# A change to a kernel

A Trainium2 kernel in raw Bass. Each change is traced through the code before it is run; then its result is given, and at the end why.

## The inputs

From the reference program:

~~~python
D_MODEL = 1024
BATCH = 1
SEQ = 256
DEPTH = 1
CTX_LEN = 256
GRID_W = 64
EPS = 1e-6
HG_HEADS = 4
HG_DK = 128
HG_DV = 128
HG_KDIM = HG_HEADS * HG_DK
HG_WIDTH = HG_HEADS * HG_DV
CHUNK = 32
HY_WIDTH = 512
HY_SHORT = 3
HY_EMB = 33
HY_FILTER_HIDDEN = 64
HY_FILTER_SCALE = 0.05
HY_DECAY_TARGET = 1e-2
HY_FAST_PCT = 0.3
HY_SLOW_PCT = 1.5
SPLIT_POINTS = (HG_KDIM, 2 * HG_KDIM, 3 * HG_KDIM, 3 * HG_KDIM + HG_WIDTH,
                3 * HG_KDIM + 2 * HG_WIDTH, 3 * HG_KDIM + 2 * HG_WIDTH + 3 * HY_WIDTH)
IN_WIDTH = 3 * HG_KDIM + 2 * HG_WIDTH + 3 * HY_WIDTH + 2 * D_MODEL
N_GROUPS = 4
EXPERTS_PER_GROUP = 8
TOP_K = 2
D_EXPERT = 512
F32 = jnp.float32
DEPTH_2 = 2
N_RET_HEADS = 4
RET_HEAD_DIM = 128
N_GLA_HEADS = 4
GLA_KEY_DIM = 64
GLA_VAL_DIM = 128
GLA_GATE_RANK = 16
GLA_GATE_NORM = 16.0
D_FF = 4 * D_MODEL
CHUNK_2 = 64
ROPE_BASE = 10000.0
LN2 = 0.6931471805599453
RET_W = N_RET_HEADS * RET_HEAD_DIM
GLA_K = N_GLA_HEADS * GLA_KEY_DIM
MIX_W = RET_W + GLA_V
def setup_inputs(seed=0):
    out = dict(first_inputs(seed))
    for name, value in second_inputs(seed + 1).items():
        if name != "x":
            out[name + "_2"] = value
    return out
def setup_inputs(seed=0):
    import zlib
    import numpy as np
    out = dict(_drawn_inputs(seed))
    spreads = {}
    factors = {'ctx': 8.0,
     'c_ctx': 8.0,
     'ada_b': 3.046,
     'norm1_g': 3.208,
     'hgrn_lb': 4.907,
     'hgrn_norm_g': 6.71,
     'hy_conv_b': 8.0,
     'hy_filt_b1': 3.816,
     'hy_filt_freq1': 5.273,
     'hy_filt_freq2': 6.138,
     'moe_router_g_b': 28.287,
     'moe_router_e_b': 24.729,
     'norm1_g_2': 4.085,
     'gla_gate_b_2': 3.722,
     'gla_norm_g_2': 8.0,
     'norm2_g_2': 4.344,
     'final_g_2': 2.712,
     'norm2_g': 2.979}
    for name, (base, spread) in spreads.items():
        noise = np.random.default_rng([zlib.crc32(name.encode()), seed]).standard_normal(out[name].shape)
        drawn = base * np.exp(spread * noise) if base else spread * noise
        out[name] = jnp.asarray(drawn.astype(out[name].dtype))
    for name, factor in factors.items():
        out[name] = (out[name] * factor).astype(out[name].dtype)
    return out
~~~

## The kernel

This version passes the check below. Parts that the changes do not touch are left out, as marked.

~~~python
from contextlib import ExitStack
import numpy as np
import concourse.bass as bass
from concourse import mybir
F32 = mybir.dt.float32
F32R = mybir.dt.float32r
BF16 = mybir.dt.bfloat16
I32 = mybir.dt.int32
ALU = mybir.AluOpType
ACT = mybir.ActivationFunctionType
AX = mybir.AxisListType
P = 128
D = 1024
KT = D // P
L = 256
TB = L // P
# ... lines 17 to 118 left out
def build(nc, T, out):
    ctx = ExitStack()
    with ctx:
# ... lines 122 to 124 left out
        def S(name):
            if name not in sems:
                sems[name] = ctx.enter_context(nc.semaphore(name))
            return sems[name]
# ... lines 129 to 218 left out
        def _(sp):
# ... lines 220 to 239 left out
            def expert(c, name, e):
# ... lines 241 to 244 left out
                elif c == MRING - 1:
                    sp.wait_ge(S("logits"), TB)
# ... lines 247 to 352 left out
        HB = A(0, 3072).bitcast(BF16).rearrange("p (n b d) -> p n b d", n=3, b=TB)
# ... lines 354 to 356 left out
        LG = A3(3680, TB, NR)
        RKM = A3(3752, TB, NX + 4)
        CMB = A3(3824, TB, NX + 4)
        SELX = A3(3896, TB, NX)
        RT = A(3960, 400)
        SGv = A(4360, 128).bitcast(BF16).rearrange("p (u b c) -> p u b c", u=2, b=TB)
# ... lines 363 to 376 left out
        NAT = A3(12424, TB, D)
        HN = A3(8328, TB, D)
# ... lines 379 to 436 left out
        def phase_end(eng, name, wait=True):
# ... lines 438 to 447 left out
        def _(pe):
# ... lines 449 to 466 left out
            def keep_busy(bank, n):
                for _ in range(n):
                    mm(ps[bank], ident, base[:, 0:512])
# ... lines 470 to 672 left out
                        mm(ps[4 + part], HFW[:, tb, ft * P:(ft + 1) * P], UN[:, tb, :], tb == 0, tb == 1, "u_spec" if part and tb else None)
            ada(GATE_ADA[1], 6, 6, 1, 5)
            for nt in range(2):
                gate_tile(10, nt)
            pe.wait_ge(S("o_inverse"), 1)
            pe.wait_ge(S("tables_in"), 32)
            pe.wait_ge(S("uv_ready"), 1)
            for tb in range(2):
                for c in range(HYT):
                    tr(ps[4 + tb][:, c * P:(c + 1) * P], UV[:, c, tb * P:(tb + 1) * P], "tokens_passed" if c == 3 else None)
            for nt in range(2, 4):
                gate_tile(10, nt)
            chunk_used()
            ada(GATE_ADA[2], 6, 6, 2, 5)
            pe.wait_ge(S("un_ready"), 2)
            spectrum_half(0)
            ada(GATE_ADA[3], 6, 6, 3, 5)
            for nt in range(2):
                gate_tile(11, nt)
            spectrum_half(1)
            for nt in range(2, 4):
                gate_tile(11, nt)
            chunk_used()
            ada(GATE_ADA[4], 6, 6, 4, 5)
            flush()
            pe.wait_ge(S("y_spec"), 2)
            for c in range(HYT):
                for ft in range(4):
                    mm(ps[4 + c // 2][:, (c % 2) * L:(c % 2) * L + L], YF[:, ft, c * P:(c + 1) * P], HINV[:, ft, :], ft == 0, ft == 3,
                       "y_time" if (c, ft) == (3, 3) else None)
            ada_turn(6, 6, 0, 5)
            def merge(nt, side):
                c = slice(nt * P, (nt + 1) * P)
                wl = as_rows(MERGE + side, slot=low)
                high, lower = ((OSh, OSl), (YBh, YBl))[side]
                for k in range(4):
                    wh = MERGEh[side][k // 2].rearrange("p (k n) -> p k n", k=2)
                    mm3(ps[nt % 4][:, side * L:(side + 1) * L], (wh[:, k % 2, c], wl[:, k, c]), (high[:, k, :], lower[:, k, :]),
                        k == 0, k == 3, "merge_mm" if (side, k) == (1, 3) else None)
            pe.wait_ge(S("w_split"), 5 + 1)
            pe.wait_ge(S("tile_free"), tiles[0])
            for nt in range(4):
                merge(nt, 0)
            phase_end(pe, "hyena")
            pe.wait_ge(S("w_split"), 5 + 2)
            for nt in range(KT):
                if nt >= 4:
                    pe.wait_ge(S("merged"), nt - 3)
                    merge(nt, 0)
                merge(nt, 1)
            pe.drain().then_inc(used, 1)
            pe.drain().then_inc(used, 1)
            def merged_out(t, k):
                n = MERGE + 2 + t // 4
                c = slice((t % 4) * P, (t % 4 + 1) * P)
                wh = MERGEh[2 + t // 4][k // 4].rearrange("p (k n) -> p k n", k=4)
                mm3(ps[4 + t % 2][:, 0:L], (wh[:, k % 4, c], as_cols(n, slot=low)[:, k, c]), (MIXh[:, k, :], MIXl[:, k, :]),
                    k == 0, k == KT - 1, "out_mm" if k == KT - 1 else None)
            pe.wait_ge(S("w_split"), 5 + 3)
            for k in range(KT):
                pe.wait_ge(S("merged"), k + 1)
                for t in range(2):
                    merged_out(t, k)
            for t in range(2, KT):
                if t == 4:
                    pe.wait_ge(S("w_split"), 5 + 4)
                pe.wait_ge(S("out_added"), t - 1)
                for k in range(KT):
                    merged_out(t, k)
                if t % 4 == 3:
# ... lines 743 to 749 stand in the diff
                pe.wait_ge(S("normed"), 16 + k + 1)
                for tb in range(TB):
                    tr(ps[2 * tb + k // 4][:, (k % 4) * P:(k % 4 + 1) * P], H[:, k, tb * P:(tb + 1) * P], "tokens_passed" if k % 4 == 3 else None)
                for tb in range(TB):
                    mm(ps[4 + tb][:, 0:NR], H[:, k, tb * P:(tb + 1) * P], WR[:, k, :], k == 0, k == KT - 1, "logits" if k == KT - 1 else None)
            pe.wait_ge(S("selected"), 1)
            pe.wait_ge(S("h_rest"), 4)
            for b in range(4):
                mm(ps[b], SW[:, 0, :], SW[:, 0:4, :], True, False)
            for k in range(KT // 2):
                stat(2, k, L, CSQ)
            pe.wait_ge(S("selected"), 2)
            mm(ps[5][:, 0:NX], SLT, SELX[:, 0, :])
            mm(ps[5][:, NX:2 * NX], ones, SELX[:, 0, :], True, False)
            mm(ps[5][:, NX:2 * NX], SLT, SELX[:, 1, :], False, True)
            mm(ps[5][:, 2 * NX:3 * NX], ones, SELX[:, 0, :], True, False)
            mm(ps[5][:, 2 * NX:3 * NX], ones, SELX[:, 1, :], False, True, inc="ranks")
            for k in range(KT // 2, KT):
                stat(2, k, L, CSQ)
            def gather(buf, bank, inc):
                for k in range(KT):
                    for part in range(3):
                        for tb in range(TB):
                            mm(ps[bank][:, k * CAP:(k + 1) * CAP], HB[:, part, tb, k * P:(k + 1) * P], SGv[:, buf, tb, :],
                               (part, tb) == (0, 0), (part, tb) == (2, 1), inc=inc if (k, part, tb) == (7, 2, 1) else None)
            def rows(e):
                u, cu = e % 2, rows_chunk(e)
                for c in (cu, cu + 1):
                    pe.wait_ge(full[c % MRING], earrived(c))
                up, gate = [eslot(c).rearrange("p (k n) -> p k n", k=KT) for c in (cu, cu + 1)]
                for k in range(KT):
                    mm(ps[4 + u][0:CAP, :], HGs[u][:, k, :], up[:, k, :], k == 0, k == KT - 1)
                    mm(ps[4 + u][CAP:2 * CAP, :], HGs[u][:, k, :], gate[:, k, :], k == 0, k == KT - 1, inc="row_sums" if k == KT - 1 else None)
                chunk_used(2)
            def expert_pair(p):
                for u in range(2):
                    pe.wait_ge(S("rows_out"), 2 * p + u + 1)
                    for nt in range(FT):
                        tr(ps[6 + u][:, nt * P:(nt + 1) * P], UGs[u][:, nt * P:(nt + 1) * P], "gate_up" if nt == FT - 1 else None)
                pe.wait_ge(S("sw_ready"), p + 1)
                if p + 1 < NP:
                    pe.wait_ge(S("hg_ready"), 2 * p + 4)
                for tb in range(TB):
                    tr(ps[5][:, tb * P:(tb + 1) * P], SWv[:, 0, tb, :], "weights_turned" if tb else None)
                if p + 1 < NP:
                    rows(2 * p + 2)
                pe.wait_ge(S("weights_out"), p + 1)
                if p + 1 < NP:
                    rows(2 * p + 3)
                pe.wait_ge(S("hidden"), 2 * p + 2)
                cd = down_chunk(p)
                for c in (cd, cd + 1):
                    pe.wait_ge(full[c % MRING], earrived(c))
                w = [eslot(c).rearrange("p (k n) -> p k n", k=4) for c in (cd, cd + 1)]
                for nb in range(2):
                    s = slice(nb * 512, (nb + 1) * 512)
                    for k in range(FT):
                        for u in range(2):
                            mm(ps[6 + nb][CAP * u:CAP * (u + 1), :], HIDs[u][:, k, :], w[u][:, k, s], k == 0, k == FT - 1,
                               inc="down" if (k, u) == (FT - 1, 1) else None)
                chunk_used(2)
                if p + 2 < NP:
                    pe.wait_ge(S("onehot"), p + 3)
                    for u in range(2):
                        pe.wait_ge(S("rows_out"), 2 * p + 2 + u + 1)
                        gather(u, 4 + u, "gathered")
                for nb in range(2):
                    s = slice(nb * 512, (nb + 1) * 512)
                    pe.wait_ge(S("ys_high"), 2 * p + nb + 1)
                    for tb in range(TB):
                        mm(ps[2 * tb + nb], PICK[:, tb * P:(tb + 1) * P], YSh[:, s], False, False)
# ... lines 821 to 827 stand in the diff
            for u in range(2):
                pe.wait_ge(S("hg_ready"), u + 1)
                rows(u)
            pe.wait_ge(S("onehot"), 2)
            for u in range(2):
                pe.wait_ge(S("rows_out"), u + 1)
                gather(u, 4 + u, "gathered")
            for p in range(NP - 1):
                expert_pair(p)
            pe.wait_ge(S("passes_known"), 1)
            more = pe.value_load(npass[0:1, 0:1])
            expert_pair(NP - 1)
            flush()
            with pe.If(more > 0):
                pe.drain().then_inc(S("over_begun"), 1)
                with pe.Fori(0, more) as q:
                    with pe.Fori(0, NX) as e:
                        g = q * NX + e
                        pe.wait_ge(S("over_onehot"), g + 1)
                        gather(0, 4, "gathered")
                        pe.wait_ge(S("over_gather_out"), g + 1)
                        pe.wait_ge(S("over_in"), g * 48 + 48)
                        for m in range(2):
                            for nt in range(FT):
                                for k in range(KT):
                                    mm(ps[5][:, m * 256 + nt * CAP:m * 256 + (nt + 1) * CAP], as_cols(m)[:, k, nt * P:(nt + 1) * P],
                                       HG[:, k * CAP:(k + 1) * CAP], k == 0, k == KT - 1,
                                       inc="gate_up" if (nt, k, m) == (FT - 1, KT - 1, 1) else None)
                        for tb in range(TB):
                            tr(ps[4][0:CAP, tb * P:(tb + 1) * P], SWv[:, 0, tb, 0:CAP], "over_turned" if tb else None)
                        pe.wait_ge(S("hidden"), NX + g + 1)
                        for nb in range(2):
                            for k in range(FT):
                                mm(ps[6 + nb][0:CAP, :], HID[:, k, :], as_rows(2)[:, k, nb * 512:(nb + 1) * 512], k == 0, k == FT - 1,
                                   inc="down" if (nb, k) == (1, FT - 1) else None)
                        pe.wait_ge(S("over_out"), g + 1)
                        for tb in range(TB):
                            for nb in range(2):
                                mm(ps[2 * tb + nb], SWT[0:CAP, tb * P:(tb + 1) * P], YS[0:CAP, nb * 512:(nb + 1) * 512], False, False,
                                   inc="over_begun" if (tb, nb) == (1, 1) else None)
            pe.drain().then_inc(S("experts_done"), 1)
            for k in range(KT):
                if k % 4 == 0:
                    pe.wait_ge(S("h_natural"), 6 + 2 * (k // 4) + 2)
                for tb in range(TB):
                    tr(ps[4 + k // 2][:, (k % 2) * L + tb * P:(k % 2) * L + (tb + 1) * P], NAT[:, tb, k * P:(k + 1) * P],
                       "tokens_passed" if (k % 2, tb) == (1, 1) else None)
# ... lines 875 to 881 stand in the diff
                mm(ps[5][:, 0:L], ones, H[:, k, 0:L], k == 0, k == KT - 1, "tokens_passed")
            pe.wait_ge(S("phase"), 4 * (PHASES.index("experts") + 1))
            ncall = 4
            for l, first, mlp in ((0, L0, MLP0), (1, L1, MLP1)):
                W = 2 * L if l == 0 else L
                for j in range(7):
                    n = first + 2 * j
                    chunk_in(n + 1)
                    wh, wl = as_cols(n + 1, slot=low), as_cols(n, slot=low)
                    if l and j < 2:
                        wh = NextHigh(j)
                    if j == 0:
                        o = [tile_bank() for nt in range(4)]
                        for k in range(KT):
                            if l:
                                pe.wait_ge(S("normed"), 56 + 2 * (k + 1))
                            else:
                                pe.wait_ge(S("h_split"), 8 + k + 1)
                            for nt in range(4):
                                for w in (wh, wl):
                                    mm(o[nt][:, 0:W], w[:, k, nt * P:(nt + 1) * P], Hh[:, k, 0:W], k == 0 and w is wh, False)
                            if l:
                                pe.wait_ge(S("h_split"), 8 + 16 + k + 1)
                            for nt in range(4):
                                mm(o[nt][:, 0:W], wh[:, k, nt * P:(nt + 1) * P], Hl[:, k, 0:W], False, k == KT - 1,
                                   "tile_done" if k == KT - 1 else None)
                    elif j in (2, 5):
                        for tb in range(4):
                            o = tile_bank()
                            c = slice(tb * P, (tb + 1) * P)
                            for k in range(KT):
                                mm3(o, (Hh[:, k, c], Hl[:, k, c]), (wh[:, k, :], wl[:, k, :]), k == 0, k == KT - 1,
                                    "tile_done" if k == KT - 1 else None)
                    else:
                        for nt in range(4):
                            wide = 2 * L if j == 1 or (j == 4 and nt >= 2) else W
                            o = tile_bank()
                            c = slice(nt * P, (nt + 1) * P)
                            for k in range(KT):
                                mm3(o[:, 0:wide], (wh[:, k, c], wl[:, k, c]), (Hh[:, k, 0:wide], Hl[:, k, 0:wide]), k == 0, k == KT - 1,
                                    "tile_done" if k == KT - 1 else None)
                    chunk_used(2)
                    if j == 2:
                        flush()
                        pe.wait_ge(S("b2_in"), 16 * (4 + 2 * l))
                        pe.wait_ge(S("tile_free"), tiles[0] - 4)
                        if l == 0:
                            pe.wait_ge(S("rms_ready"), 5)
                        for m, M in enumerate((RQ, RK)):
                            for h in range(RT_H):
                                mm(ps[4 + m * 2 + h // 2][:, (h % 2) * L:(h % 2 + 1) * L], PERM, M[:, h, 0:L],
                                   inc="swapped" if h % 2 else None)
                n = first + 14
                chunk_in(n + 1)
                wh, wl = as_cols(n + 1, 32, slot=low), as_cols(n, 32, slot=low)
                o = tile_bank()
                for k in range(KT):
                    mm3(o[0:32, :], (wh[:, k, :], wl[:, k, :]), (Hh[:, k, :], Hl[:, k, :]), k == 0, k == KT - 1,
                        "tile_done" if k == KT - 1 else None)
                chunk_used(2)
                flush()
                phase_end(pe, f"l{l}_in")
                sides = (0, 1) if l == 0 else (0,)
                def keys_turned(h):
                    for tb in range(2):
                        tr(ps[4][:, tb * P:(tb + 1) * P], RK[:, h, L + tb * P:L + (tb + 1) * P], "rk_turned" if tb else None)
                def scores(h, side):
                    for sblk in range(2):
                        mm(ps[6 + side][:, sblk * L:(sblk + 1) * L], RK[:, h, side * L + sblk * P:side * L + (sblk + 1) * P],
                           RQ[:, h, side * L:(side + 1) * L], inc="r_scores" if sblk else None)
# ... lines 952 to 1160 left out
        def _(act):
# ... lines 1162 to 1332 left out
            for i, b in enumerate(TURNED):
                act.wait_ge(S("tokens_passed"), 2 + i + 1)
                A_(by_blocks(HB[:, 0, b // 2, :], b % 2), ps[b][:, :].rearrange("t (p k) -> t k p", k=KT), ACT.Copy).then_inc(S("h_natural"), 1)
            for tb in range(TB):
                act.wait_ge(S("h_rest"), 3 + tb)
                A_(HB[:, 1, tb, :], HN[:, tb, :], ACT.Copy).then_inc(S("h_natural"), 1)
# ... lines 1339 to 1393 left out
            for nb in range(2):
                for tb in range(TB):
                    A_(NAT[:, tb, nb * 512:(nb + 1) * 512], ps[2 * tb + nb][:, :], ACT.Copy).then_inc(S("h_natural"), 1)
# ... lines 1397 to 1550 left out
                            act.wait_ge(used, n - back + 1 + chunks)
                            high_w1(n)
                        if not (l and isinstance(i, int) and u == 0):
                            n, turns, chunks, back = mlp_chunks(l, u, 1, i)
                            act.wait_ge(full[n % RING], arrived(n) + turns)
                            act.wait_ge(used, n - back + 1 + chunks)
                            A_(W2h, slot(n), ACT.Copy).then_inc(S("w_high"), 1)
                        for nt in range(4):
                            n = 32 * l + (i * 2 + u) * 4 + nt + 1
                            act.wait_ge(S("hid_mm"), n)
                            A_(HA[:, nt, 0:W], ps[nt][:, 0:W], ACT.Relu).then_inc(S("hid_relu"), 1)
                            act.wait_ge(S("hid_relu"), n)
                            A_(HAh[:, nt, 0:W], HA[:, nt, 0:W], ACT.Square)
                            A_(HA[:, nt, 0:W], HA[:, nt, 0:W], ACT.Square).then_inc(S("hid_square"), 1)
                        if l == 0 and isinstance(i, int) and u == 0:
                            ada_rows(7, 7, 0, ADA_COLS)
                            act.wait_ge(S("b2_in"), 16 * 5)
                            A_(CSIL, CSIL, ACT.Silu).then_inc(S("silu_c"), 1)
                mlp_pair(0)
                with act.Fori(1, 4) as i:
                    mlp_pair(i)
                tables()
                for k in range(KT):
                    act.wait_ge(S("mlp_bank_free"), 66 * l + 2 + 56 + k + 1)
                    square(k, W).then_inc(S("squares"), 1)
                    if l == 0 and 1 <= k <= 4:
                        c, a = (k - 1) // 2, (k - 1) % 2
                        n = L1 + 2 * c
                        if a == 0:
                            act.wait_ge(full[n % RING], arrived(n))
                        if k == 1:
                            act.wait_ge(used, MLP0 + 28 + 1)
                        A_(NEXTh[k - 1], slot(n)[:, 2048 * a:2048 * (a + 1)], ACT.Copy).then_inc(S("high_copied"), 1)
                if l:
                    mean_root(7, L)
                phase_end(act, f"l{l}_mlp")
        @block.gpsimd
        def _(pool):
            G = nc.gpsimd
            def bring(dst, src, sem):
                pool.dma_start(dst, src).then_inc(S(sem), 16)
            added = [0]
            def add_squares(call, n):
                for k in range(1, KT - 2):
                    pool.wait_ge(S("squares"), 8 * call + k + 1)
                    if added[0]:
                        pool.wait_ge(S("squares_added"), added[0])
                    added[0] += 1
                    G.tensor_tensor(H[:, 0, 0:n], H[:, 0, 0:n], H[:, k, 0:n], ALU.add).then_inc(S("squares_added"), 1)
            tall = lambda a: a.rearrange("(k p) n -> p k n", p=P)
            bring(vecs[:, :], T["vecs"], "vecs_in")
            bring(base[:, :], T["base"], "base_in")
            bring(f_z[0:33, :], T["hy_z"], "filter_in")
            bring(f_w1[0:33, :], T["hy_filt_w1"], "filter_in")
            bring(f_w2[0:64, :], T["hy_filt_w2"], "filter_in")
            bring(f_w3[0:64, :], T["hy_filt_w3"], "filter_in")
            bring(A(15360, 4096), T["hy"], "tables_in")
            bring(X[:, :, 0:L], tall(T["x"]), "x_in")
            bring(A3(0, KT, L), tall(T["pos"]), "x_in")
            bring(X[:, :, L:2 * L], tall(T["ctx"]), "x_in")
            add_squares(0, 2 * L)
            phase_end(pool, "filters")
            pool.wait_ge(S("ada_turned"), 5)
            bring(hmask, T["hg_mask"].rearrange("p (a b) -> p a b", a=2), "x_in")
            phase_end(pool, "projected")
            phase_end(pool, "scan_b")
            bring(A(15360, 2048), T["hy"][:, 0:2048], "tables_in")
            phase_end(pool, "hyena")
            bring(X[:, :, L:2 * L], tall(T["ctx_2"]), "b2_in")
            bring(mtab, T["moe"], "tables_in")
# ... lines 1621 to 1631 stand in the diff
            i.then_inc(S("pool_ready"), 1)
# ... lines 1633 to 1639 stand in the diff
            bring(gmask, T["b2_mask"].rearrange("p (a b) -> p a b", a=2), "b2_in")
            for l in range(LAYERS):
                bring(GUP[0:32, :, :], T["gup"][l].rearrange("d r n -> r d n"), "b2_in")
                if l:
                    phase_end(pool, "l0_mlp")
                    pool.wait_ge(S("tile_done"), 48 + 29 + 8)
                W = 2 * L if l == 0 else L
                def head_args(h):
                    w, q = WD_RQD[l][h]
                    lf, lb_ = lgam[:, h:h + 1], lgam[:, 4 + h:5 + h]
                    c = 3 * (l * RT_H + h)
                    G.tensor_scalar(w, EF, lf, None, ALU.mult)
                    G.tensor_scalar(q, EB, lb_, None, ALU.mult).then_inc(S("r_arg"), 1)
                    pool.wait_ge(S("r_arg"), c + 1)
                    G.tensor_tensor(w, w, q, ALU.add).then_inc(S("r_arg"), 1)
                    pool.wait_ge(S("r_arg"), c + 2)
                    G.tensor_scalar(q[:, 0, :], ROWT[0], lf, None, ALU.mult)
                    G.tensor_scalar(q[:, 1, :], ROWT[1], lb_, None, ALU.mult).then_inc(S("r_arg"), 1)
                pool.wait_ge(S("lgam"), l + 1)
                pool.wait_ge(S("b2_in"), 16 * (4 + 2 * l))
                head_args(0)
                pool.wait_ge(S("h_split"), 16 * (l + 1))
                for h in range(1, 2 + 2 * l):
                    head_args(h)
                phase_end(pool, f"l{l}_in")
                for h in range(2 + 2 * l, RT_H):
                    head_args(h)
                pool.wait_ge(S("r_head"), RT_H * l + 4)
                G.memset(GSC[0], 0.0).then_inc(S("gsc_clear"), 1)
                pool.wait_ge(S("y_ready"), 10 * l + 4)
                G.memset(GSC[1], 0.0).then_inc(S("gsc_clear"), 1)
                phase_end(pool, f"l{l}_att")
                def low_w1(i, u, halves=range(2)):
                    n = mlp_chunks(l, u, 0, i)[0]
                    for a in halves:
                        s = slice(2048 * a, 2048 * (a + 1))
                        pool.wait_ge(S("w_high"), 24 * l + (i * 2 + u) * 3 + a + 1)
                        G.tensor_tensor(low(n)[:, s], slot(n)[:, s], W1h[:, s].bitcast(F32), ALU.subtract).then_inc(S("w1_split"), 1)
                pool.wait_ge(S("y_ready"), 10 * l + KT + 2)
                low_w1(0, 0, range(2 - l))
                add_squares(4 + 2 * l, W)
                phase_end(pool, f"l{l}_out")
                if l == 0:
                    bring(CSIL, T["c_all_2"].rearrange("p (a d) -> p a d", a=2), "b2_in")
                def mlp_pair(i):
                    for u in range(2):
                        j = i * 2 + u
                        if not (isinstance(i, int) and u == 0):
                            low_w1(i, u)
                        for nt in range(4):
                            pool.wait_ge(S("hid_square"), 32 * l + j * 4 + nt + 1)
                            G.tensor_tensor(HAl[:, nt, 0:W], HA[:, nt, 0:W], HAh[:, nt, 0:W].bitcast(F32), ALU.subtract)\
                                .then_inc(S("hid_out"), 1)
                mlp_pair(0)
                with pool.Fori(1, 4) as i:
                    mlp_pair(i)
                add_squares(5 + 2 * l, W)
                if l:
                    phase_end(pool, "l1_mlp")
        @block.vector
        def _(dve):
            V = nc.vector
            own = [0]
            lows = [0]
            def link(ins):
                own[0] += 1
                ins.then_inc(S("dve_own"), 1)
                dve.wait_ge(S("dve_own"), own[0])
            def bc(ap, shape):
                return ap.broadcast_to(shape)
            def take_chunk(b, g, bank, c0, V=1, ncols=512):
# ... lines 1711 to 1727 left out
            def low_half(b, which, k, s, high=Hh):
# ... lines 1729 to 1731 left out
                return V.scalar_tensor_tensor(Hl[:, k, c], H[:, k, c], mod[:, b, 24 * which + k, s:s + 1], high[:, k, c].bitcast(F32),
                                              ALU.add, ALU.subtract)
# ... lines 1734 to 1755 left out
            V.tensor_tensor(lbc[:, 8:16], vec("lb", 0, 8), lbc[:, 0:8], ALU.subtract)
            V.tensor_tensor(lbc[:, 16:24], vec("lb", 8, 8), lbc[:, 0:8], ALU.subtract).then_inc(S("lb_arg"), 1)
            TWO_PI, ROUND = 2 * np.pi, 12582912.0
            HI = 6.28125
            for i in range(2):
# ... lines 1761 to 1767 left out
                link(V.tensor_scalar(k, k, ROUND, None, ALU.subtract))
# ... lines 1769 to 1783 left out
            def split_first(j):
# ... lines 1785 to 1787 left out
                V.tensor_tensor(low(n), slot(n), W0h[j % 2].bitcast(F32), ALU.subtract).then_inc(S("w_split"), 1)
            def first_low(a):
# ... lines 1790 to 1792 left out
                V.tensor_tensor(low(n)[:, s], slot(n)[:, s], W0h[0][:, s].bitcast(F32), ALU.subtract).then_inc(S("w_split"), 1)
# ... lines 1794 to 1805 left out
            def scan_prep(d):
# ... lines 1807 to 1819 left out
                V.tensor_tensor(KM[d], KM[d], LC[d], ALU.subtract).then_inc(S("ctx_arg"), 1)
                v = lambda a: a.rearrange("p h (c k) -> p h c k", k=HG_C)
                mid, end = (16, 31) if d == 0 else (15, 0)
                for h in range(HG_H):
# ... lines 1824 to 1826 left out
                    V.tensor_tensor(QM[d][:, h, :].rearrange("p (c k) -> p c k", k=HG_C), B, m, ALU.subtract)
                    i = V.tensor_tensor(QD[d][:, h, :].rearrange("p (c k) -> p c k", k=HG_C), e, B, ALU.subtract)
# ... lines 1829 to 1885 left out
            V.tensor_tensor(OSl, OS, OSh.bitcast(F32), ALU.subtract)
            def merge_low(m, a):
                c = slice(2048 * a, 2048 * (a + 1))
                dve.wait_ge(S("high_copied"), 2 + 2 * m + a + 1)
                i = V.tensor_tensor(low(MERGE + m)[:, c], slot(MERGE + m)[:, c], MERGEh[m][a].bitcast(F32), ALU.subtract)
                if a:
                    i.then_inc(S("w_split"), 1)
            for f in range(2):
# ... lines 1894 to 1899 left out
                V.tensor_tensor(YF[:, f, :], YF[:, f, :], UT[:, 0, :], ALU.subtract)
# ... lines 1901 to 1914 left out
            V.tensor_tensor(YBl, YB, YBh.bitcast(F32), ALU.subtract)
            phase_end(dve, "hyena")
            merge_low(2, 0)
            for nt in range(KT):
# ... lines 1919 to 1924 left out
                V.tensor_tensor(MIXl[:, nt, :], MIX[:, nt, :], MIXh[:, nt, :].bitcast(F32), ALU.subtract).then_inc(S("merged"), 1)
                if nt == 4:
                    merge_low(2, 1)
            merge_low(3, 0)
            take_chunk(1, 6, 6, 28, 5)
            dve.wait_ge(S("ada_out"), 2 + 7)
            gains(0, (1,))
            gains(1)
            V.tensor_tensor(gsc[:, 1, 0, :, 0], gsc[:, 1, 0, :, 0], vec("fin", 0, 8), ALU.mult)
            link(V.tensor_tensor(lbc[:, 0:8], vec("fin", 0, 8), vec("fin", 0, 8), ALU.mult))
            V.tensor_scalar(lbc[:, 0:8], lbc[:, 0:8], EPS, None, ALU.add)
            for t in range(KT):
                dve.wait_ge(S("out_mm"), t + 1)
                V.scalar_tensor_tensor(X[:, t, 0:L], ps[4 + t % 2][:, 0:L], mod[:, 0, 16 + t, 0:1], X[:, t, 0:L],
                                       ALU.mult, ALU.add).then_inc(S("out_added"), 1)
                if t == 1:
                    merge_low(3, 1)
            phase_end(dve, "merged")
            norm(1, 0, 1, (0,), False)
            V.memset(SW, 0.0).then_inc(S("selected"), 1)
            V.memset(RKM[:, :, NX:NX + 4], -1.0)
            V.memset(CMB[:, :, NX:NX + 4], 0.0)
            for i, b in enumerate(TURNED):
                dve.wait_ge(S("h_natural"), i + 1)
                V.tensor_tensor(by_blocks(HN[:, b // 2, :], b % 2), ps[b][:, :].rearrange("t (p k) -> t k p", k=KT),
                                by_blocks(HB[:, 0, b // 2, :], b % 2), ALU.subtract).then_inc(S("h_rest"), 1)
            for tb in range(TB):
                dve.wait_ge(S("logits"), tb + 1)
                i = V.tensor_tensor(LG[:, tb, :], ps[4 + tb][:, 0:NR], vec("rbias", 0, NR), ALU.add)
            link(i)
            def r3(off, n):
                return RT[:, off:off + 2 * n].rearrange("p (a b) -> p a b", a=2)
            def onehot_of_max(x, n, mx, cum, oh):
                link(V.tensor_reduce(mx, x, AX.X, ALU.max))
                link(V.tensor_tensor(oh, x, bc(mx, [P, TB, n]), ALU.is_equal))
                for b in range(TB):
                    i = V.tensor_tensor_scan(cum[:, b, :], bc(ones[:, 0:1], [P, n]), oh[:, b, :], 0.0, ALU.mult, ALU.add)
                link(i)
                link(V.scalar_tensor_tensor(oh, cum, 1.0, oh, ALU.is_equal, ALU.mult))
            gm, gcum, goh = r3(0, 1), r3(24, 4), r3(32, 4)
            gl_ = LG[:, :, 0:NG]
            onehot_of_max(gl_, NG, gm, gcum, goh)
            V.tensor_tensor(r3(16, 4), gl_, bc(gm, [P, TB, NG]), ALU.subtract).then_inc(S("rt_arg"), 1)
            prod = RT[:, 48:112].rearrange("p (b g e) -> p b g e", b=TB, g=NG)
            for b in range(TB):
                i = V.tensor_tensor(prod[:, b], LG[:, b, NG:NR].rearrange("p (g e) -> p g e", g=NG),
                                    bc(goh[:, b, :].unsqueeze(2), [P, NG, NE]), ALU.mult)
            link(i)
            el = r3(112, NE)
            for b in range(TB):
                i = V.tensor_reduce(el[:, b, :], prod[:, b].rearrange("p g e -> p e g"), AX.X, ALU.add)
            link(i)
            m1, c1, o1 = r3(128, 1), r3(130, NE), r3(146, NE)
            m2, c2, o2, el2 = r3(162, 1), r3(164, NE), r3(180, NE), r3(220, NE)
            onehot_of_max(el, NE, m1, c1, o1)
            link(V.scalar_tensor_tensor(el2, o1, -1e30, el, ALU.mult, ALU.add))
            onehot_of_max(el2, NE, m2, c2, o2)
            ex = r3(200, 1)
            V.tensor_tensor(ex, m2, m1, ALU.subtract).then_inc(S("rt_arg"), 1)
            dve.wait_ge(S("rt_exp"), 2)
            zs, one_e, w1, w2 = r3(240, 1), r3(242, 1), r3(244, 1), r3(246, 1)
            V.tensor_reduce(zs, r3(16, 4), AX.X, ALU.add)
            link(V.tensor_scalar(one_e, ex, 1.0, None, ALU.add))
            link(V.tensor_tensor(zs, zs, one_e, ALU.mult))
            link(V.reciprocal(w1, zs))
            link(V.tensor_tensor(w2, w1, ex, ALU.mult))
            s8, c8, t8 = r3(250, NE), r3(266, NE), r3(282, NE)
            V.tensor_tensor(s8, o1, o2, ALU.add)
            V.tensor_tensor(c8, o1, bc(w1, [P, TB, NE]), ALU.mult)
            link(V.tensor_tensor(t8, o2, bc(w2, [P, TB, NE]), ALU.mult))
            link(V.tensor_tensor(c8, c8, t8, ALU.add))
            for b in range(TB):
                ohb = bc(goh[:, b, :].unsqueeze(2), [P, NG, NE])
# ... lines 1998 to 2003 stand in the diff
            link(V.tensor_scalar(RKM[:, :, 0:NX], RKM[:, :, 0:NX], -1.0, None, ALU.add))
            cnt, over = RT[0:1, 300:301], RT[0:1, 301:304]
            link(V.tensor_reduce(cnt, ps[5][0:1, 2 * NX:3 * NX], AX.X, ALU.max))
            for k in range(3):
                i = V.tensor_scalar(over[:, k:k + 1], cnt, float(CAP * (k + 1)), None, ALU.is_gt)
            link(i)
            link(V.tensor_reduce(RT[0:1, 304:305], over, AX.X, ALU.add))
            V.tensor_copy(npass[0:1, 0:1], RT[0:1, 304:305]).then_inc(S("passes_known"), 1)
            def onehot(e, buf):
                for tb in range(TB):
                    i = V.tensor_scalar(SGv[:, buf, tb, :], IOTA[:, 0:CAP], RKM[:, tb, bass.ds(e, 1)], None, ALU.is_equal)
                return i
            def weighted(e, buf, sem):
                for tb in range(TB):
                    i = V.tensor_scalar(SWv[:, buf, tb, :], IOTA, RKM[:, tb, bass.ds(e, 1)], CMB[:, tb, bass.ds(e, 1)],
                                        ALU.is_equal, ALU.mult)
                i.then_inc(S(sem), 1)
            def onehots(p):
                for u in range(2):
                    i = onehot(2 * p + u, u)
                i.then_inc(S("onehot"), 1)
            def pair_weights(p):
                for u in range(2):
                    for tb in range(TB):
                        i = V.tensor_scalar(SWv[:, 0, tb, u * CAP:(u + 1) * CAP], IOTA[:, 0:CAP], RKM[:, tb, 2 * p + u:2 * p + u + 1],
                                            CMB[:, tb, 2 * p + u:2 * p + u + 1], ALU.is_equal, ALU.mult)
                i.then_inc(S("sw_ready"), 1)
            def expert_pair(p):
                for u in range(2):
                    dve.wait_ge(S("silu"), 2 * p + u + 1)
                    V.tensor_tensor(HIDs[u], SILs[u], ps[6 + u][:, :].rearrange("p (a b) -> p a b", a=FT)[:, :, 0:CAP], ALU.mult)\
                        .then_inc(S("hidden"), 1)
                dve.wait_ge(S("weights_turned"), p + 1)
                V.tensor_scalar(PICK, ps[5][:, 0:L], 0.0, None, ALU.is_gt)
                V.tensor_reduce(WSL, ps[5][:, 0:L], AX.X, ALU.add).then_inc(S("weights_out"), 1)
                if p + 1 < NP:
                    pair_weights(p + 1)
                if p + 2 < NP:
                    dve.wait_ge(S("gathered"), 2 * p + 4)
                    onehots(p + 2)
                for nb in range(2):
                    s = slice(nb * 512, (nb + 1) * 512)
                    dve.wait_ge(S("ys_high"), 2 * p + nb + 1)
                    V.scalar_tensor_tensor(YSl[:, s], ps[6 + nb][:, :], WSL, YSh[:, s].bitcast(F32), ALU.mult, ALU.subtract)\
                        .then_inc(S("ys_low"), 1)
            onehots(0)
            pair_weights(0)
            dve.wait_ge(S("gathered"), 2)
            onehots(1)
            for p in range(NP - 1):
                expert_pair(p)
            dve.wait_ge(S("passes_known"), 1)
            more = dve.value_load(npass[0:1, 0:1])
            expert_pair(NP - 1)
            with dve.If(more > 0):
                with dve.Fori(0, more) as q:
                    dve.wait_ge(S("over_begun"), q * NX + 1)
                    V.tensor_scalar(RKM, RKM, -float(CAP), None, ALU.add).then_inc(S("over_ranked"), 1)
                    with dve.Fori(0, NX) as e:
                        g = q * NX + e
                        dve.wait_ge(S("over_ranked"), q + 1)
                        dve.wait_ge(S("over_begun"), g + 1)
                        onehot(e, 0)
                        weighted(e, 0, "over_onehot")
                        dve.wait_ge(S("silu"), NX + g + 1)
                        V.tensor_tensor(HID, SIL, ps[5][:, 256:512].rearrange("p (a b) -> p a b", a=FT), ALU.mult).then_inc(S("hidden"), 1)
                        dve.wait_ge(S("over_turned"), g + 1)
                        V.tensor_copy(SWT[0:CAP, :], ps[4][0:CAP, 0:L]).then_inc(S("over_weights"), 1)
            dve.wait_ge(S("experts_done"), 1)
            def split_chunk(n, c=KT * 512):
                dve.wait_ge(full[n % RING], arrived(n))
                dve.wait_ge(used, n + 1 - RING + 1)
                link(V.tensor_copy(low(n + 1)[:, 0:c], slot(n)[:, 0:c]))
                V.tensor_tensor(low(n)[:, 0:c], slot(n)[:, 0:c], low(n + 1)[:, 0:c].bitcast(F32), ALU.subtract)\
# ... lines 2078 to 2105 left out
            for l in range(LAYERS):
                W = 2 * L if l == 0 else L
                first = (L0, L1)[l]
                if l:
# ... lines 2110 to 2112 left out
                    for a in range(2):
                        s = slice(2048 * a, 2048 * (a + 1))
                        dve.wait_ge(S("high_copied"), 12 + 2 + a + 1)
                        i = V.tensor_tensor(low(n)[:, s], slot(n)[:, s], NEXTh[2 + a].bitcast(F32), ALU.subtract)
# ... lines 2117 to 2166 left out
                def gate_sums(d):
                    dve.wait_ge(S("g_soft"), 2 * l + d + 1)
                    link(V.scalar_tensor_tensor(GLg[d], GT1[d], 0.0, GLg[d], ALU.min, ALU.subtract))
# ... lines 2170 to 2175 left out
                def gate_args(d):
                    v = by_chunk(GLg[d])
                    mid, end = (63, 127) if d == 0 else (64, 0)
                    V.tensor_tensor(by_chunk(GT1[d]), v, bc(v[:, :, mid:mid + 1], [P, 8, P]), ALU.subtract)
                    V.tensor_tensor(by_chunk(GKE[d]), bc(v[:, :, end:end + 1], [P, 8, P]), v, ALU.subtract).then_inc(S("g_arg"), 1)
# ... lines 2181 to 2256 left out
                for a in range(2):
                    dve.wait_ge(S("high_copied"), 10 + 6 * l + a + 1)
                    i = V.tensor_tensor(YTl[a][:, :, 0:W], YT[:, 4 * a:4 * a + 4, 0:W], YTh[:, 4 * a:4 * a + 4, 0:W].bitcast(F32), ALU.subtract)
                i.then_inc(S("y_ready"), 1)
                dve.wait_ge(S("y_ready"), 10 * l + KT + 1)
                V.tensor_tensor(low(n), slot(n), WOh.bitcast(F32), ALU.subtract).then_inc(S("y_ready"), 1)
                for t in range(KT):
                    dve.wait_ge(S("w_out_mm"), 8 * l + t + 1)
                    add(t, ps[OUT_BANK[t]], 16).then_inc(S("w_out_added"), 1)
                    if l and t == 1:
                        dve.wait_ge(S("w_high"), 24 + 2)
                        V.tensor_tensor(low(MLP1)[:, 2048:4096], slot(MLP1)[:, 2048:4096], W1h[:, 2048:4096].bitcast(F32), ALU.subtract)\
                            .then_inc(S("w1_split"), 1)
                def low_w2(n, a, b):
                    return V.tensor_tensor(low(n)[:, a:b], slot(n)[:, a:b], W2h[:, a:b].bitcast(F32), ALU.subtract)
# ... lines 2272 to 2279 left out
                def mlp_pair(i):
                    for u in range(2):
# ... lines 2282 to 2292 left out
                        for t in range(KT):
# ... lines 2294 to 2297 left out
                            if l == 0 and closing and t in (2, 3):
# ... lines 2299 to 2301 left out
                                i_ = V.tensor_tensor(low(L1)[:, s], slot(L1)[:, s], NEXTh[a].bitcast(F32), ALU.subtract)
# ... lines 2303 to 2335 left out
    I = {k: np.asarray(v) for k, v in inputs.items()}
# ... lines 2337 to 2384 left out
~~~

## The check

Each version is built for the chip and then run in the instruction-level simulator with its race detector on. The run must end, and the outputs must be finite and agree with the reference within bounds. A version can fail by a data race, a semaphore race, a deadlock, NaN or inf, wrong values, a read of memory that it has not written, or a refusal by the build. The simulator fills memory that was never written with NaN and refuses most reads of bytes that still belong to an earlier tile.

## Change 1, to the kernel above

~~~diff
--- before.py
+++ after.py
@@ -743,7 +743,7 @@
                     chunk_used()
             sums(1, 2, L)
             phase_end(pe, "merged", wait=False)
-            keep_busy(7, 5)
+            keep_busy(7, 2)
             pe.wait_ge(S("phase"), 4 * (PHASES.index("merged") + 1))
             pe.wait_ge(S("tables_in"), 64)
             for k in range(KT):
@@ -821,7 +821,7 @@
                     pe.wait_ge(S("ys_low"), 2 * p + nb + 1)
                     for tb in range(TB):
                         mm(ps[2 * tb + nb], PICK[:, tb * P:(tb + 1) * P], YSl[:, s], False, False)
-            pe.wait_ge(S("pool_ready"), 1)
+            pe.wait_ge(S("h_rest"), 6)
             pe.wait_ge(S("onehot"), 1)
             for u in range(2):
                 gather(u, 4 + u, "gathered")
@@ -875,7 +875,7 @@
             for k in range(KT):
                 pe.wait_ge(S("squares"), 8 * 3 + k + 1)
                 if k == 0:
-                    pe.wait_ge(S("pool_ready"), 2)
+                    pe.wait_ge(S("pool_ready"), 1)
                 mm(ps[1][:, 0:L], FIN2[:, k, :], H[:, k, 0:L], k == 0, k == KT - 1, "sum_ready" if k == KT - 1 else None)
             phase_end(pe, "experts", wait=False)
             for k in range(KT):
@@ -1621,11 +1621,7 @@
             bring(WR, tall(T["wr"]), "tables_in")
             add_squares(1, L)
             phase_end(pool, "merged")
-            for tb in range(TB):
-                pool.wait_ge(S("h_natural"), 4 + tb + 1)
-                i = G.tensor_tensor(HB[:, 2, tb, :], HN[:, tb, :], HB[:, 1, tb, :], ALU.subtract)
-            i.then_inc(S("pool_ready"), 1)
-            pool.wait_ge(S("pool_ready"), 1)
+            pool.wait_ge(S("h_rest"), 6)
             pool.wait_ge(S("sum_ready"), 3)
             for k in range(KT):
                 i = G.tensor_scalar(FIN2[:, k, :], ones, lbc[:, k:k + 1], None, ALU.mult)
@@ -1633,7 +1629,7 @@
             pool.wait_ge(full[L0 % RING], arrived(L0))
             pool.wait_ge(used, freed(L0 + 1))
             G.tensor_copy(low(L0 + 1), slot(L0)).then_inc(S("pool_ready"), 1)
-            pool.wait_ge(S("pool_ready"), 3)
+            pool.wait_ge(S("pool_ready"), 2)
             G.tensor_tensor(low(L0), slot(L0), low(L0 + 1).bitcast(F32), ALU.subtract).then_inc(full[(L0 + 1) % RING], 16)
             phase_end(pool, "experts")
             bring(b2t, T["b2"], "b2_in")
@@ -1998,6 +1994,9 @@
                 V.tensor_tensor(CMB[:, b, 0:NX].rearrange("p (g e) -> p g e", g=NG), bc(c8[:, b:b + 1, :], [P, NG, NE]), ohb, ALU.mult)
                 i = V.tensor_tensor(SELX[:, b, :].rearrange("p (g e) -> p g e", g=NG), bc(s8[:, b:b + 1, :], [P, NG, NE]), ohb, ALU.mult)
             i.then_inc(S("selected"), 1)
+            for tb in range(TB):
+                dve.wait_ge(S("h_natural"), 4 + tb + 1)
+                V.tensor_tensor(HB[:, 2, tb, :], HN[:, tb, :], HB[:, 1, tb, :], ALU.subtract).then_inc(S("h_rest"), 1)
             dve.wait_ge(S("ranks"), 1)
             dve.wait_ge(S("selected"), 2)
             link(V.scalar_tensor_tensor(RKM[:, :, 0:NX], ps[5][:, 0:2 * NX].rearrange("p (a b) -> p a b", a=2), 1.0, SELX, ALU.add, ALU.mult))
~~~

### Trace

1. The hunks in order.
 - PE: `keep_busy(7, 5)` becomes `keep_busy(7, 2)`; bank 7, operands `ident` and `base`.
 - PE: before the first gathers, `pool_ready >= 1` becomes `h_rest >= 6`.
 - PE: before the FIN2 matmuls, `pool_ready >= 2` becomes `>= 1`.
 - Pool: the two subtractions into `HB[:, 2, tb, :]`, their increment and the wait on it go; `pool.wait_ge(S("h_rest"), 6)` comes in.
 - Pool: the wait before the `low(L0)` subtraction goes from `pool_ready >= 3` to `>= 2`.
 - DVE: after `selected` reaches 2, two subtractions write `HB[:, 2, tb, :]`, each after `h_natural >= 4 + tb + 1` and each incrementing `h_rest`.

2. `keep_busy`. It issues n matmuls `mm(ps[bank], ident, base[:, 0:512])`, a result nobody is shown reading. Dropping three shortens PE time only, unless something counts them. `mm` has an optional `inc`, not passed here. The next line waits for `phase` at 4 * (index + 1), a semaphore order. Does bank 7 depend on the number? Two remain, writing the same bytes. Nothing closes on timing.

3. `h_rest` counts. DVE's loop `for i, b in enumerate(TURNED)` increments once per bank. Passing PE code waits `h_rest >= 4` before `mm(ps[b], SW...)` for b in 0..3, and ACT waits `h_rest >= 3 + tb`, so TURNED has four banks (0..3) and `h_rest` is 4 after it. The two new increments give 5 and 6. ACT's waits: tb=0 needs 3, tb=1 needs 4. With b//2 as the token block, HN[:, 0] complete at 2 if TURNED were 0,1,2,3. The wait of 3 suggests another order such as 0,2,1,3, where block 0 is complete at 3. Either way the fourth covers block 1. Can the value 3 or 4 be met by a new increment instead? The new ones come after `h_natural >= 5`, and that fifth increment is ACT's own copy after `h_rest >= 3`. All increments of `h_rest` are on DVE in one in-order queue, so the fifth follows the fourth. PE's `h_rest >= 4` likewise has a fixed set of increments.

4. `h_natural` counts. ACT does four increments (TURNED) then two for HB part 1: 5 and 6. DVE's tb=0 waits for 5, tb=1 for 6. Later increments come from the NAT copies, four of them, giving 7..10; PE waits `6 + 2*(k//4) + 2`, that is 8 and 10, consistent. Those come after `experts_done`, much later, so 5 and 6 are met only by the intended copies. ACT is in order. The old Pool code used the same numbers.

5. Deadlock on DVE? The DVE now stalls at `h_natural >= 5` and 6 after `selected` = 2.
 ACT must reach the HB part 1 copies: these need `h_rest` 3 and 4, both issued by DVE earlier. ACT also supplies `rt_exp` 2, which DVE waits for before these lines; lines 1339 onward hold it most likely, after the copies in ACT order, and the lines are left out. The copies stand printed before line 1339; the `rt_exp` work is at 1339-1393 or before 1333. In neither case does ACT need anything from DVE after `selected` 2 to finish the two printed copies, as they wait on `h_rest` 3 and 4 only. Between ACT's TURNED loop and them nothing is hidden. `tokens_passed` comes from PE transposes which wait on `normed`, earlier than the point. So both waits are met.

6. PE side: before the first gathers the order is `selected` 1, `h_rest` 4, SW clears, stats, `selected` 2, ranks, stats, then expert code. Where does `h_rest >= 6` sit?
 The final lines printed in the diff put it after `expert_pair`'s definition, then `onehot >= 1`, `gather`. DVE reaches `h_rest` 6 right after `selected` 2, without PE's `ranks`: the `ranks` wait stands after the new lines. PE's `ranks` is issued after `selected` 2 and `stat`, and needs only `selected`. No cycle: DVE's new lines need ACT only.
 The two `stat` loops read `CSQ`, fed by Pool or ACT at `squares`; `stat` is not printed. Its inputs existed before and do not depend on the moved work, except through Pool's stream (step 7).

7. Pool stream: `add_squares(1, L)`, `phase_end(pool, "merged")`, then `h_rest >= 6`, `sum_ready >= 3`, FIN2 scalars. `sum_ready` 3 comes from PE's third stat (call index 2) after the loops. The old order made Pool finish HB before `sum_ready`; the new order waits for DVE. Is anyone waiting for Pool before `h_rest` 6? PE's `pool_ready >= 1` now for FIN2 is late. DVE is not waiting on Pool. No cycle.
 The FIN2 line's increment: the loop ends, and lines 1628-1632 in the new numbering hold `i = G.tensor_scalar(FIN2...)` followed by one unprinted line at old 1632, which is printed in the kernel as `i.then_inc(S("pool_ready"), 1)`. So FIN2 gives `pool_ready` 1.

8. `pool_ready` recount. Old: HB 1, FIN2 2, `low(L0+1)` copy 3. New: FIN2 1, copy 2. PE waits 1 for FIN2: right. Pool waits 2 before reading `low(L0 + 1)`: right. Any other waiter on `pool_ready`? The pool region prints none later; ACT and DVE lines left out could hold one. The printed text has none with a stale number; the hidden lines are not to be guessed.
 A wait at 1 with Pool's FIN2 loop: only the last instruction increments. Pool's Q7 cores are not mutually ordered, but completion of the last on all eight cores implies each core did its earlier shares. Closed.

9. What did FIN2 occupy, and does Pool's wait protect it? The old wait `pool_ready >= 1` after HB made later Pool writes follow the HB reads of HN. FIN2 may alias HN (A offset 8328) or `NAT`; FIN2's address is not printed. With `h_rest >= 6` Pool waits until both DVE subtractions completed, so reads of HN by DVE and by ACT (HB part 1, via `h_natural` 5, 6 that DVE waited for) are transitively ordered. That keeps the same strength as before.

10. Who else overwrites HN afterwards? HN occupies 8328 to 8328 + 2*1024 = 10376. Later writers in the experts phase (HGs, SILs, YS and others) are on ACT and DVE at unprinted addresses.
 Formerly an ACT write over HN needed order behind Pool's read; it got that through PE's `pool_ready` wait, then `gathered`. Now PE waits for `h_rest` 6 in the same place, so `gathered` still carries it. DVE's own later writes, such as `SGv` at 4360 through `onehots(0)` and `PICK`, come after its own subtractions in queue order. Write-after-read on one engine: between them DVE has `ranks`, and several `link` waits, each waiting for a later DVE instruction's completion.
 The SGv bytes at 4360 lie outside HN and HB (0 to 3072).

11. The read-after-write on DVE itself: HN was written by DVE's TURNED subtractions. The Vector page warns that DRAIN does not make a same-engine read-after-write safe, so a semaphore is needed. DVE waits on `h_natural >= 4 + tb + 1`; ACT's copy tb was released by `h_rest >= 3 + tb`.
 For tb=0: ACT saw `h_rest` 3, hence the third subtraction finished. For HN[:, 0] to be complete at 3, TURNED must have both block-0 banks in its first three; ACT's own copy reads `HN[:, 0, :]` under the same condition, so the needed data is exactly ordered. For tb=1, `h_rest` 4 gives all. HB[:, 1, tb, :] is ACT's write, ordered by its increment. So the three operands are covered, and through a semaphore.

12. Write of HB part 2. HB spans A(0, 3072) as bf16: 3 parts × 2 × 1024. Earlier users of those bytes: `A3(0, KT, L)` and the hyena region. Old Pool wrote after `phase_end(pool, "merged")`; DVE also passed `phase_end(dve, "merged")` before `norm`. Do `norm`, or H tables, use bytes 2048 to 3072 in this phase? ACT's copies write parts 0 and 1 under the same phase. Part 2 was writable by Pool as soon as `h_natural` 5 held; DVE now writes after the same condition and more, so later still. The next reader is PE's gather, after `h_rest` 6. The next overwrite comes after the gathers.

13. Operand legality: the output is bf16 in SBUF, HN fp32 and HB bf16 inputs, all full 128 partitions from partition 0, so no quadrant mismatch. The subtraction matches the Pool one in fp32 compute, with the same rounding to bf16. A two-SBUF-input DVE instruction contends with Pool's port only in time.

14. Semaphore race check on `h_rest` at 5 and 6: two DVE increments back to back without a wait between. Waits are only at 6 for PE and Pool, which needs all six, so order is irrelevant. The PE wait `h_rest >= 4` and ACT waits 3, 4 may still be pending when 5 arrives? For ACT's wait for 3 no: step 3. For PE: `h_rest >= 4` can be passed late when the value is already 5 or 6, and the fourth increment completed before the fifth. The DVE tb=0 subtraction could only precede the fourth if out of order; the many `link` waits between them rule that out.

15. Weighing. Counts agree: `h_rest` 4 + 2, `pool_ready` 1 and 2, `h_natural` 5 and 6. The riskiest new access is DVE's read of HN and HB part 1, closed by `dve.wait_ge(S("h_natural"), 4 + tb + 1)`; Pool's FIN2 writes are closed by `pool.wait_ge(S("h_rest"), 6)`. The remaining doubt is a hidden user of `pool_ready` or `h_rest` in omitted lines. The forecast is a pass.

Verdict before the run: it passes the check (chance of passing: 88 in 100).

### Result

The version passed the check. It also gave the right result on a Trainium2 chip.

## Why change 1 passed

A near version failed with a data race:

~~~text
RaceCondition: Single-core race (core 0)
WRITE(arena) without proper synchronization with prior op READ(arena) which is DVE instruction #341, but this WRITE is only synchronized with DVE instructions through #339.
Prior Instruction I-13752 : DVE TensorTensor wait:S[h_natural]>=6 out=[dt.bfloat16@arena_set+5120:[[51200, 128], [1, 1024]]] in=[dt.float32@arena_set+9352:[[25600, 128], [1, 1024]], dt.bfloat16@arena_set+3072:[[51200, 128], [1, 1024]]] op=AluOpType.subtract  update:S[h_rest]++1
[cut]
~~~

From that version to this one:

~~~diff
--- before.py
+++ after.py
@@ -1622,4 +1622,5 @@
             add_squares(1, L)
             phase_end(pool, "merged")
+            pool.wait_ge(S("h_rest"), 6)
             pool.wait_ge(S("sum_ready"), 3)
             for k in range(KT):
~~~

The change moves the third-part subtraction from Pool to DVE. Pool's removed `pool.wait_ge(S("pool_ready"), 1)` had also kept Pool's following writes behind its own reads of HN and HB. With the reads on DVE, the only thing on Pool that orders its FIN2 loop after them is `pool.wait_ge(S("h_rest"), 6)`.

The near version lacks exactly that line. Its message shows DVE #341 reading fp32 at 9352, which is HN block 1 (8328 + 1024), and bf16 at 3072, which is HB part 1, block 1. It writes 5120, which is HB part 2, block 1. The conflicting WRITE was synchronized with DVE only through #339. The message does not name the writer; it is likely the FIN2 writes, released by `sum_ready` alone. FIN2's address is not printed.

Six is the right count: four TURNED increments and two from the new subtractions. PE waits for the same six before `gather`, and `pool_ready` shifts down by one at both remaining printed waits. On DVE, `h_natural` 5 and 6 order the operands; the Vector page says same-engine order alone does not make a read-after-write safe. The deciding rule, that reads must complete before another engine overwrites their bytes, comes from the message.

The trace in hindsight. The forecast was right. Step 9 decided it: it asked whether FIN2 might alias HN and closed that with the `h_rest` wait on Pool. The near run confirms that some later write overlaps the bytes DVE #341 reads.

Step 7 is false in "lines 1628-1632 in the new numbering": FIN2's `tensor_scalar` is 1627 and the increment 1628. The count of 1 stands. Step 12's "bytes 2048 to 3072" are 4-byte words: the message's bf16 offset 5120 is word 2560. Step 14 is false in "back to back without a wait between": the second subtraction waits for `h_natural` 6, as the message shows. Its conclusion stands, since PE and Pool wait for all six.

Step 5's place for `rt_exp`, step 7's source of `sum_ready` 3 and step 9's FIN2 address rested on left-out lines. The pass settles the doubt about a hidden stale wait on `pool_ready` or `h_rest` only for the paths that the run took.

To carry over. When reads move from one engine to another, check which later writes on the old engine were held back by a wait that went with them, and that a wait on the new reader's final count replaces it.
